# A change to a kernel

A Trainium2 kernel in Tile. Each change is traced through the code before it is run; then its result is given, and at the end why.

## The inputs

From the reference program:

~~~python
D_MODEL = 1024
BATCH = 1
SEQ = 256
DEPTH = 2
N_EVEN = (DEPTH + 1) // 2
N_ODD = DEPTH // 2
D_FF = 2816
RMS_EPS = 1e-6
MIX_WIDTH = D_MODEL
GMLP_WIDTH = MIX_WIDTH // 2
GMLP_GROUPS = 4
GMLP_GROUP_DIM = GMLP_WIDTH // GMLP_GROUPS
GMLP_CHUNK = 128
MOBA_WIDTH = MIX_WIDTH - GMLP_WIDTH
MOBA_HEAD_DIM = 128
MOBA_HEADS = MOBA_WIDTH // MOBA_HEAD_DIM
MOBA_BLOCK = 256
MOBA_TOPK = 3
MOBA_Q_CHUNK = 64
ROPE_THETA = 500000.0
ROT_DIM = MOBA_HEAD_DIM // 4
HYB_IN_WIDTH = 2 * GMLP_WIDTH + 3 * MOBA_WIDTH
CONV_WIDTH = 3
CONV_DIM = D_MODEL
NEG_INF = -1e30
kernel_name = 'hybrid_gmlp_moba_shortconv_macaron'
_drawn_inputs = setup_inputs
def setup_inputs(seed: int = 0) -> dict:
    key = jax.random.key(seed)
    ks = jax.random.split(key, 16)
    def nrm(k, shape, fan_in):
        return jax.random.normal(k, shape, jnp.float32) * (fan_in ** -0.5)
    def gain(k, shape):
        return 1.0 + 0.02 * jax.random.normal(k, shape, jnp.float32)
    return {
        'x': jax.random.normal(ks[0], (BATCH, SEQ, D_MODEL), jnp.float32),
        'positions': jnp.broadcast_to(jnp.arange(SEQ, dtype=jnp.int32)[None, :], (BATCH, SEQ)),
        'ffn_norm': gain(ks[1], (DEPTH, 2, D_MODEL)),
        'ffn_w_gate': nrm(ks[2], (DEPTH, 2, D_MODEL, D_FF), D_MODEL),
        'ffn_w_up': nrm(ks[3], (DEPTH, 2, D_MODEL, D_FF), D_MODEL),
        'ffn_w_down': nrm(ks[4], (DEPTH, 2, D_FF, D_MODEL), D_FF),
        'mix_norm': gain(ks[5], (DEPTH, D_MODEL)),
        'hyb_w_in': nrm(ks[6], (N_EVEN, D_MODEL, HYB_IN_WIDTH), D_MODEL),
        'gmlp_v_norm': gain(ks[7], (N_EVEN, GMLP_WIDTH)),
        'gmlp_w_s': nrm(ks[8], (N_EVEN, GMLP_GROUPS, GMLP_CHUNK, GMLP_CHUNK), GMLP_CHUNK),
        'gmlp_b_s': 1.0 + 0.1 * jax.random.normal(ks[9], (N_EVEN, GMLP_GROUPS, GMLP_CHUNK), jnp.float32),
        'hyb_w_out': nrm(ks[10], (N_EVEN, MIX_WIDTH, D_MODEL), MIX_WIDTH),
        'conv_w_in': nrm(ks[11], (N_ODD, D_MODEL, 3 * CONV_DIM), D_MODEL),
        'conv_w': nrm(ks[12], (N_ODD, CONV_WIDTH, CONV_DIM), CONV_WIDTH),
        'conv_w_out': nrm(ks[13], (N_ODD, CONV_DIM, D_MODEL), CONV_DIM),
        'final_norm': gain(ks[14], (D_MODEL,)),
    }
def setup_inputs(seed=0):
    import zlib
    import numpy as np
    out = dict(_drawn_inputs(seed))
    spreads = {}
    factors = {'ffn_norm': 2.903, 'gmlp_v_norm': 24.603, 'final_norm': 8.257, 'gmlp_b_s': 3.157}
    for name, (base, spread) in spreads.items():
        noise = np.random.default_rng([zlib.crc32(name.encode()), seed]).standard_normal(out[name].shape)
        drawn = base * np.exp(spread * noise) if base else spread * noise
        out[name] = jnp.asarray(drawn.astype(out[name].dtype))
    for name, factor in factors.items():
        out[name] = (out[name] * factor).astype(out[name].dtype)
    return out
~~~

## The kernel

This version passes the check below. Parts that the changes do not touch are left out, as marked.

~~~python
import math
from contextlib import ExitStack
import numpy as np
import concourse.bass as bass
import concourse.tile as tile
from concourse import mybir
from concourse._compat import with_exitstack
F32 = mybir.dt.float32
FR = mybir.dt.float32r
I32 = mybir.dt.int32
AF = mybir.ActivationFunctionType
ALU = mybir.AluOpType
AX = mybir.AxisListType
PSUM = bass.MemoryType.PSUM
P = 128
S = 256
NT = S // P
D = 1024
KB = D // P
FF = 2816
FB = FF // P
EPS = 1e-6
H = 4
# ... lines 24 to 74 stand in the diff
    def next(self, later=False):
        i = self.used
        self.used += 1
        if not later:
            self.catch_up()
        parts = self.parts.pop(i)
        return parts["whi"], parts["wlo"]
@with_exitstack
def block_kernel(ctx: ExitStack, tc: tile.TileContext, a, out):
    nc = tc.nc
    const = ctx.enter_context(tc.tile_pool(name="const", bufs=1))
    wpool = ctx.enter_context(tc.tile_pool(name="w", bufs=1))
# ... lines 87 to 136 stand in the diff
                            pattern=[[-1, P]], channel_multiplier=1)
    ones = const.tile([P, P], F32, name="ones")
    nc.vector.memset(ones, 1.0)
    causal = const.tile([P, NT * P], F32, name="causal")
# ... lines 141 to 143 left out
    warm = const.tile([P, 1], F32, name="warm")
    gains = {}
    def gain_rows(dma, sources):
        rows = act.tile([P, P], F32, tag="rows", bufs=2, name="rows")
        nc.vector.memset(rows, 0.0)
        r0 = 0
        for _, v in sources:
            dma.dma_start(rows[r0:r0 + v.shape[0]], v)
            r0 += v.shape[0]
        def columns():
            m = misc()
            nc.tensor.transpose(m[:, :P], rows, ident)
            g = const.tile([P, r0], F32, name=f"gains_{sources[0][0]}")
            nc.vector.tensor_copy(g, m[:, :r0])
            c = 0
            for name, v in sources:
                gains[name] = g[:, c:c + v.shape[0]]
                c += v.shape[0]
        return columns
    def gain(name, i):
        return gains[name][:, i:i + 1]
    def mm_t(dst, w, x, start, stop):
# ... lines 166 to 171 stand in the diff
        nc.tensor.matmul(dst[:, :S], whi, x[:, S:], start=False, stop=False, skip_group_check=True)
        nc.tensor.matmul(dst[:, :S], wlo, x[:, :S], start=False, stop=stop, skip_group_check=True)
    def mm_n(dst, x, w, start, stop):
        (whi, wlo), (xhi, xlo) = w, x
        nc.tensor.matmul(dst, xhi, whi, start=start, stop=False, skip_group_check=True)
        nc.tensor.matmul(dst, xhi, wlo, start=False, stop=False, skip_group_check=True)
        nc.tensor.matmul(dst, xlo, whi, start=False, stop=stop, skip_group_check=True)
    def rsqrt(dst, src, scale, bias=EPS):
        n = src.shape[-1]
        def tmp(name, dtype=F32):
            return act.tile([P, n], dtype, tag=f"rs_{name}{n}", bufs=1, name=f"rs_{name}")
        v, h, q, z = tmp("v"), tmp("h", I32), tmp("q"), tmp("z")
        nc.vector.tensor_scalar(v, src, scale, bias, op0=ALU.mult, op1=ALU.add)
        nc.vector.tensor_scalar(h, v.bitcast(I32), 1, None, op0=ALU.logical_shift_right)
        nc.vector.tensor_scalar(h, h, -1.0, float(0x5F1FFFF9), op0=ALU.mult, op1=ALU.add)
        y = h.bitcast(F32)
        k = 0.375
        nc.vector.scalar_tensor_tensor(q, y, -0.703952253 * k, y, op0=ALU.mult, op1=ALU.mult)
        nc.vector.tensor_tensor(q, q, v, op=ALU.mult)
        nc.vector.scalar_tensor_tensor(z, q, 0.703952253 * 2.38924456 * k, y, op0=ALU.add, op1=ALU.mult)
        nc.vector.scalar_tensor_tensor(q, z, 1.0 / (k * k), z, op0=ALU.mult, op1=ALU.mult)
        nc.vector.tensor_tensor(q, q, v, op=ALU.mult)
        nc.vector.scalar_tensor_tensor(q, q, -10.0 / 3.0, q, op0=ALU.add, op1=ALU.mult)
        nc.vector.scalar_tensor_tensor(dst, q, 5.0, z, op0=ALU.add, op1=ALU.mult)
    def rsqrt_root(dst, src, scale, bias):
        v, q, y = (act.tile([P, 1], F32, tag=f"rr_{name}", bufs=1, name=f"rr_{name}") for name in "vqy")
        nc.scalar.activation(y, src, AF.Sqrt, scale=scale, bias=bias)
        nc.vector.tensor_scalar(v, src, scale, bias, op0=ALU.mult, op1=ALU.add)
# ... lines 200 to 202 left out
        nc.vector.scalar_tensor_tensor(dst, q, 1.5, y, op0=ALU.add, op1=ALU.mult)
    def half(t, b):
        return t[:, b * S:(b + 1) * S]
    xT = [const.tile([P, 2 * S], F32, name=f"xT{c}") for c in range(KB // 2)]
    class Norm:
        def __init__(self, gain_of):
            self.gain_of = gain_of
            self.x = [None] * KB
            self.acc = act.tile([P, 2 * S], F32, tag="acc", bufs=1, name="acc")
            self.sums = self.rstd = self.rbc = None
        def parts(self, c, src):
# ... lines 214 to 217 left out
            for b in range(2):
                d = 2 * c + b
                hi, lo = half(self.x[d], 0), half(self.x[d], 1)
                nc.vector.scalar_tensor_tensor(lo, half(src, b), self.gain_of(d), hi.bitcast(F32),
                                               op0=ALU.mult, op1=ALU.subtract)
        def squares(self, c):
            if c == 0:
                nc.scalar.activation(self.acc, xT[c], AF.Square)
            else:
                sq = act.tile([P, 2 * S], F32, tag="sq", bufs=2, name="sq")
                nc.scalar.activation(sq, xT[c], AF.Square)
                nc.vector.tensor_tensor(self.acc, self.acc, sq, op=ALU.add)
            if c == KB // 2 - 1:
                self.sums = act.tile([P, S], F32, tag="sums", bufs=1, name="sums")
                nc.vector.tensor_tensor(self.sums, half(self.acc, 0), half(self.acc, 1), op=ALU.add)
        def column(self):
            m = misc()
            for t in range(NT):
                nc.tensor.matmul(m[:, t:t + 1], self.sums[:, t * P:(t + 1) * P], ones[:, :1], start=True, stop=True)
# ... lines 237 to 250 stand in the diff
            norm.parts(c, xT[c])
    def pair(t):
        return t.rearrange("p (b s) -> p b s", b=2)
    def big(name, dtype=F32):
        return act.tile([P, 2, 512], dtype, tag="h", bufs=11, name=name)
    def split(src, j, late=False):
        x = big(f"hx{j}", FR)
        hi, lo = x[:, :, :S], x[:, :, S:]
        nc.scalar.activation(hi, pair(src), AF.Copy)
        def low():
            nc.vector.tensor_tensor(lo, pair(src), hi.bitcast(F32), op=ALU.subtract)
        if late:
            W.afterwards(low)
        else:
            low()
        return [x[:, b] for b in range(2)]
    def copied(p, tag):
        r = act.tile([P, 2 * S], F32, tag=tag, bufs=2, name=tag)
        nc.scalar.activation(pair(r), p, AF.Copy)
        return r
    def added(p, tag):
        r = copied(p[:, :, S:], tag)
        nc.vector.tensor_tensor(pair(r), pair(r), p[:, :, :S], op=ALU.add)
        return r
    def by_token(x, row, tag):
        r = x if len(x.shape) == 2 else act.tile([P, 2 * S], F32, tag=tag, bufs=2, name=tag)
        nc.vector.tensor_tensor(pair(r), pair(x) if len(x.shape) == 2 else x, row.to_broadcast([P, 2, S]),
                                op=ALU.mult)
        return r
    def wcol(w, k, c):
        return w[0][:, k, c * P:(c + 1) * P], w[1][:, k, c * P:(c + 1) * P]
    def t_step(tiles, k, x, start, stop, mm=mm_t):
        for w, p in tiles:
            for b in range(2):
# ... lines 285 to 356 stand in the diff
    small = {}
    def load_small():
        small["turn"] = gain_rows(nc.sync, [
            ("mix", a["mix_norm"].rearrange("l (b p) -> (l b) p", p=P)),
            ("vn", a["gmlp_v_norm"].rearrange("l (b p) -> (l b) p", p=P)),
            ("cw", a["conv_w"].rearrange("l i (b p) -> (l i b) p", p=P))])
        pos = small["pos"] = const.tile([P, NT], I32, name="pos_i")
        nc.sync.dma_start(pos, a["positions"][0].rearrange("(t p) -> p t", p=P))
# ... lines 365 to 373 stand in the diff
                                pattern=[[0, H], [-1, P]], channel_multiplier=1)
    def v3(x):
        return x.rearrange("p (t i) -> p t i", t=NT)
    def angles():
        n = NT * HALF
        def tmp(name):
            return const.tile([P, n], F32, name=name)
        posf = const.tile([P, NT, 1], F32, name="posf")
        nc.vector.tensor_copy(posf[:, :, 0], small["pos"])
        ang, k, kh, kl = tmp("ang"), tmp("ang_k"), tmp("ang_kh"), tmp("ang_kl")
        nc.vector.tensor_tensor(v3(ang), posf.to_broadcast([P, NT, HALF]),
                                small["invf"][:, None, :].to_broadcast([P, NT, HALF]), op=ALU.mult)
# ... lines 386 to 403 left out
    def sines():
        ang, ng = small["ang"]
        sn, cs = (const.tile([P, NT * HALF], F32, name=name) for name in ("sin1", "cos1"))
        nc.scalar.activation(sn, ang, AF.Sin)
        nc.scalar.activation(cs, ng, AF.Sin)
        small["sc"] = sn, cs
    def tables():
        sn, cs = small["sc"]
        cc = const.tile([P, NT, 1, 2, HALF], F32, name="cos2")
        ss = const.tile([P, NT, 1, 2, HALF], F32, name="sin2")
        for j in range(2):
            nc.vector.tensor_copy(cc[:, :, 0, j], v3(cs))
        nc.vector.tensor_scalar(ss[:, :, 0, 0], v3(sn), -1.0, None, op0=ALU.mult)
        nc.vector.tensor_copy(ss[:, :, 0, 1], v3(sn))
        small["rot"] = cc, ss
    def turn_small():
        small["turn"]()
# ... lines 421 to 427 stand in the diff
    xin = act.tile([P, NT, D], F32, tag="xn", bufs=1, name="xin")
    x_src = a["x"][0].rearrange("(t p) d -> p t d", p=P)
    def load_x(c):
        nc.sync.dma_start(xin[:, :, c * S:(c + 1) * S], x_src[:, :, c * S:(c + 1) * S])
    load_x(0)
    for c in range(KB // 2):
        W.load_piece(0, 2 * c, 2 * c + 2)
# ... lines 435 to 441 stand in the diff
    turn()
    norm = Norm(lambda d: gain("ffn", d))
    turned = []
    def turn_x(c, p):
        for b in range(2):
            for t in range(NT):
                nc.tensor.transpose(p[:, b * S + t * P:b * S + (t + 1) * P],
                                    xin[:, t, (2 * c + b) * P:(2 * c + b + 1) * P], ident)
        turned.append(p)
    def prepare(c):
        s, e = 2 * c, 2 * c + 2
        W.high(0, s, e)
        W.low(0, s, e)
        norm.parts(c, turned[c])
        W.high(1, s, e)
        W.low(1, s, e)
    for c in range(2):
        turn_x(c, misc())
# ... lines 460 to 466 stand in the diff
                turn_x(c, p[:, c - 2])
            for c in range(2, KB // 2):
                prepare(c)
    for _ in opened:
# ... lines 471 to 489 stand in the diff
        for c in range(2):
            w = W.next()
            for kk in range(4):
                k = 4 * c + kk
                for t in range(NT):
                    mm_n(p[:, t], tuple(half(norm.x[k], j)[:, t * P:(t + 1) * P] for j in range(2)),
                         (w[0][:, kk], w[1][:, kk]), k == 0, k == KB - 1)
            if c == 0 and mid is not None:
                mid()
        return p
    def scaled(p, name, func=AF.Copy):
        r = big(name)
# ... lines 502 to 504 left out
    def rotary(xs):
        cc, ss = small["rot"]
        for t, x in enumerate(xs):
# ... lines 508 to 510 left out
            tb = act.tile([P, H, 2, HALF], F32, tag="rot_b", bufs=2, name="rot_b")
            nc.vector.tensor_tensor(ta, rot, cc[:, t].to_broadcast([P, H, 2, HALF]), op=ALU.mult)
            for j in range(2):
                nc.vector.tensor_tensor(tb[:, :, j], rot[:, :, 1 - j], ss[:, t, :, j].to_broadcast([P, H, HALF]),
                                        op=ALU.mult)
            nc.vector.tensor_tensor(rot, ta, tb, op=ALU.add)
    def heads_t(xs, name):
        r, p = big(name), ps()
        for t, x in enumerate(xs):
            for h in range(H):
                nc.tensor.transpose(p[:, t, h * P:(h + 1) * P], x[:, h * P:(h + 1) * P], ident)
        for t in range(NT):
            nc.scalar.activation(r[:, t], p[:, t], AF.Copy)
# ... lines 524 to 535 stand in the diff
        state["qt"] = heads_t(state["q"], "qT")
    vg_ps = project(take_k)
    q_t, k_t = state["qt"], heads_t(state["k"], "kT")
    vg = scaled(vg_ps, "vg", AF.Gelu_apprx_tanh)
    ssq = act.tile([P, NT], F32, tag="ssq", name="ssq")
    for t in range(NT):
        junk = act.tile([P, 512], F32, tag="ev_g", bufs=2, name="junk")
# ... lines 543 to 545 left out
    def scores():
        s0p, s1p = misc(), ps()
# ... lines 548 to 556 left out
        for pr, sp, t, n in ((pr0[:, 0], s0p, 0, 4), (pr1[:, 0], s1p[:, 0], 1, 2), (pr1[:, 1], s1p[:, 1], 1, 2)):
# ... lines 558 to 565 left out
            for h in range(n):
                nc.scalar.activation(pr[:, h], pr[:, h], AF.Exp, bias=mx[:, h:h + 1], scale=sc,
                                     accum_out=sm[:, h:h + 1])
            groups.append((t, n, pr, sm))
        r2 = act.tile([P, NT], F32, tag="vrstd", name="vrstd")
        rsqrt(r2, ssq, 1.0 / 512)
        for t in range(NT):
            nc.vector.tensor_scalar(vg[t], vg[t], r2[:, t:t + 1], None, op0=ALU.mult)
    def normalize():
        for t, n, pr, sm in groups:
# ... lines 576 to 589 stand in the diff
    v_sb = scaled(v_ps, "v")
    pt_ab, pt_c = big("pt_ab"), big("pt_c")
    pt_a = [pt_ab[:, c].rearrange("p (h k) -> p h k", h=2) for c in range(2)]
    pt_b = pt_c[:, 0].rearrange("p (h k) -> p h k", h=H)
    p = misc()
    for h in range(H):
        nc.tensor.transpose(p[:, h * P:(h + 1) * P], groups[0][2][:, h], ident)
    for c in range(2):
        nc.vector.tensor_copy(pt_a[c][:, :, :P], p[:, c * S:(c + 1) * S].rearrange("p (h k) -> p h k", h=2))
    p = ps()
# ... lines 600 to 608 left out
    def mix():
# ... lines 610 to 616 left out
                    nc.tensor.matmul(p[:, o:o + P], vg[n][:, g * P:(g + 1) * P], small["wt"][:, g],
                                     start=True, stop=True)
        for c in range(2):
            p, m = m_ps[:, c], ms[:, c]
            for b in range(2):
                g = 2 * c + b
                nc.vector.scalar_tensor_tensor(
                    half(m, b).rearrange("p (n t) -> p n t", n=NT), half(p, b).rearrange("p (n t) -> p n t", n=NT),
                    gain("vn", g), small["b"][:, g:g + 1].to_broadcast([P, NT, P]), op0=ALU.mult, op1=ALU.add)
            mixed.append(m)
    heads = []
    def attend():
        o_ps = [misc(), misc()]
        for c in range(2):
            p = o_ps[c]
            for b in range(2):
                h = 2 * c + b
                hs = slice(h * P, (h + 1) * P)
                nc.tensor.matmul(half(p, b), v_sb[0][:, hs], pt_a[c][:, b], start=True, stop=False)
# ... lines 636 to 642 stand in the diff
    nxt = Norm(lambda d: gain("ffn", KB + d))
    out_projection(cat, nxt, (0, 1, 4, 5, 6, 7, 2, 3))
    norm = nxt
    nxt = Norm(lambda d: gain("ffn", 2 * KB + d))
    ffn(norm, nxt)
    norm = nxt
    nxt = Norm(lambda d: gain("mix", KB + d))
    ffn(norm, nxt)
    norm = nxt
    conv = []
    def convolve(c, cp, xp, r2):
        z = act.tile([P, 2, S + 2], F32, tag="z", bufs=2, name="z")
# ... lines 655 to 660 left out
        for i in (1, 0):
            for b in range(2):
                d = 2 * c + b
                nc.vector.scalar_tensor_tensor(half(y, b), z[:, b, i:i + S], gain("cw", i * KB + d), half(y, b),
                                               op0=ALU.mult, op1=ALU.add)
        nc.vector.tensor_tensor(pair(y), pair(y), norm.rbc2, op=ALU.mult)
        return y
    def conv_pair():
        return t_pair(norm.x, mm=mm_s)[:, :, :S]
    first = []
    for p, tag in zip(open_pairs(norm.x, mm=mm_s), ("ev_g", "ev_u")):
        first.append(copied(p[:, :, :S], tag))
    W.catch_up()
# ... lines 674 to 679 stand in the diff
    for c in range(KB // 2):
        if c == 0:
            cn = copied(conv_pair(), "ev_g")
            W.flush()
            y = convolve(c, cp, xp, r2bc)
        nc.vector.tensor_tensor(pair(y), bp, pair(y), op=ALU.mult)
        conv += split(y, f"v{c}")
        if c < KB // 2 - 1:
            cp, xp = cn if c == 0 else conv_pair(), conv_pair()
            y = convolve(c + 1, cp, xp, r2bc)
            bp = conv_pair()
# ... lines 691 to 698 stand in the diff
    def back():
        for c in range(2):
            p2 = ps()
            for t in range(NT):
                p = p2[:, t]
                for j in range(4):
                    src = xT[2 * c + j // 2][:, (j % 2) * S + t * P:(j % 2) * S + (t + 1) * P]
                    nc.tensor.transpose(p[:, j * P:(j + 1) * P], src, ident)
# ... lines 707 to 713 stand in the diff
            mm_n(y, tuple(half(h[f], j)[:, ts_] for j in range(2)), (w[0][:, f - f0, lo:hi], w[1][:, f - f0, lo:hi]),
                 f == 0, f == FB - 1)
    def finish(y, t, lo, hi, part):
        o = xn[:, t, lo:hi]
        nc.vector.scalar_tensor_tensor(o, y, 0.5, o, op0=ALU.mult, op1=ALU.add)
        junk = act.tile([P, 512], F32, tag="ev_g", bufs=2, name="junk")
        nc.scalar.activation(junk[:, :hi - lo], o, AF.Square, accum_out=part)
    def gained(t, lo, hi):
        nc.vector.tensor_tensor(xn[:, t, lo:hi], xn[:, t, lo:hi], g_bc[:, lo:hi], op=ALU.mult)
    sums = [act.tile([P, 4], F32, tag="ssq_f", bufs=2, name=f"ssq_f{t}") for t in range(NT)]
    base = [act.tile([P, 1], F32, tag="base", bufs=2, name=f"base{t}") for t in range(NT)]
    rf = [act.tile([P, 1], F32, tag="rfin", bufs=2, name=f"rfin{t}") for t in range(NT)]
    blocks = [range(f, min(f + 4, FB)) for f in range(0, FB, 4)]
    p0, p1 = ps(), ps()
    y0 = [p0[:, t] for t in range(NT)]
# ... lines 729 to 734 stand in the diff
        w = W.next()
        if fs[0] == 0:
            for t in range(NT):
                finish(y0[t], t, 0, 512, sums[t][:, 0:1])
                nc.vector.tensor_scalar(base[t], sums[t][:, 0:1], 1.0 / D, EPS, op0=ALU.mult, op1=ALU.add)
                gained(t, 0, 512)
        for t in range(NT):
            for y, lo, hi in y1[t]:
                down(y[:, :hi - lo], w, fs[0], fs, t, lo - 512, hi - 512)
    last = [(fs, W.next()) for fs in blocks[2:]]
    for t in range(NT):
        for j, (y, lo, hi) in enumerate(y1[t]):
            y = y[:, :hi - lo]
            for fs, w in last:
                down(y, w, fs[0], fs, t, lo - 512, hi - 512)
            finish(y, t, lo, hi, sums[t][:, 1 + j:2 + j])
            if hi < D:
                nc.vector.scalar_tensor_tensor(base[t], sums[t][:, 1 + j:2 + j], 1.0 / D, base[t],
                                               op0=ALU.mult, op1=ALU.add)
                gained(t, lo, hi)
            else:
                rsqrt_root(rf[t], sums[t][:, 1 + j:2 + j], 1.0 / D, base[t])
                o = act.tile([P, 512], F32, tag="sq", bufs=2, name="out_a")
                nc.scalar.activation(o, xn[:, t, :512], AF.Copy, scale=rf[t])
                nc.sync.dma_start(out[0, t * P:(t + 1) * P, :512], o)
                o = act.tile([P, 512], F32, tag="ev_u", bufs=2, name="out_b")
# ... lines 761 to 783 left out
~~~

## The check

Each version is built for the chip and then run in the instruction-level simulator with its race detector on. The run must end, and the outputs must be finite and agree with the reference within bounds. A version can fail by a data race, a semaphore race, a deadlock, NaN or inf, wrong values, a read of memory that it has not written, or a refusal by the build. The simulator fills memory that was never written with NaN and refuses most reads of bytes that still belong to an earlier tile. Tile gives a tile its slot at its first write; tiles of one tag take their slots in the order in which the code first writes them, while other ready work may be reordered; a deadlock over slots is found when the kernel is built.

## Change 1, to the kernel above

~~~diff
--- before.py
+++ after.py
@@ -24,51 +24,69 @@
 HD = 128
 HALF = 16
 NEG = -1e30
-RAW_BUFS = 3
-W_BUFS = 4
-AHEAD = W_BUFS - 1
+RAW_BUFS = 5
+HI_BUFS = 4
+LO_BUFS = 3
+AHEAD = 3
+ORDER = "nnsnsnsnssnsnssnsnssnsnssn"
+class Item:
+    def __init__(self, loads, split, sums=(), drop=None):
+        self.loads, self.sums, self.split = loads, sums, split
+        self.drop = [split] if drop is None else drop
 class Weights:
-    def __init__(self, nc, pool, sources):
-        self.nc, self.pool, self.src = nc, pool, sources
+    def __init__(self, nc, pool, items):
+        self.nc, self.pool, self.items = nc, pool, items
+        self.src = [load for item in items for load in item.loads]
+        self.shapes = {name: tuple(src.shape) for name, src in self.src if src is not None}
         self.loaded = self.highs = self.lows = self.used = 0
         self.raw, self.parts, self.queue = {}, {}, []
+        self.free = [f"raw{i}" for i in range(RAW_BUFS)]
     def load_piece(self, i, s, e):
-        src = self.src[i]
-        _, a, b = src.shape
-        if i not in self.raw:
-            self.raw[i] = self.pool.tile([P, a, b], F32, tag="raw", bufs=RAW_BUFS, name=f"raw{i}")
+        name, src = self.src[i]
+        if name not in self.raw:
+            tag = self.free.pop(0)
+            shape = list(src.shape) if src is not None else [P, 4, 512]
+            self.raw[name] = self.pool.tile(shape, F32, tag=tag, bufs=1, name="raw"), tag
             self.loaded = i + 1
-        self.nc.sync.dma_start(self.raw[i][:, s:e], src[:, s:e])
+        if src is not None:
+            self.nc.sync.dma_start(self.raw[name][0][:, s:e], src[:, s:e])
     def load(self):
-        while self.loaded < min(len(self.src), self.lows + RAW_BUFS):
-            i = self.loaded
-            self.load_piece(i, 0, self.src[i].shape[1])
+        while self.loaded < len(self.src) and self.free:
+            src = self.src[self.loaded][1]
+            self.load_piece(self.loaded, 0, 0 if src is None else src.shape[1])
+    def tile(self, i):
+        return self.raw[self.items[i].split][0]
     def part(self, i, tag):
-        _, a, b = self.src[i].shape
         parts = self.parts.setdefault(i, {})
         if tag not in parts:
-            parts[tag] = self.pool.tile([P, a, b], FR, tag=tag, bufs=W_BUFS, name=f"{tag}{i}")
+            parts[tag] = self.pool.tile(list(self.tile(i).shape), FR, tag=tag,
+                                        bufs=HI_BUFS if tag == "whi" else LO_BUFS, name=f"{tag}{i}")
         return parts[tag]
+    def sum(self, i):
+        for dst, x, y, op in self.items[i].sums:
+            self.nc.vector.tensor_tensor(self.raw[dst][0], self.raw[x][0], self.raw[y][0], op=op)
     def high(self, i, s, e):
-        self.nc.scalar.activation(self.part(i, "whi")[:, s:e], self.raw[i][:, s:e], AF.Copy)
+        self.nc.scalar.activation(self.part(i, "whi")[:, s:e], self.tile(i)[:, s:e], AF.Copy)
         self.highs = i + 1
     def low(self, i, s, e):
-        hi, lo = self.part(i, "whi"), self.part(i, "wlo")
-        self.nc.vector.tensor_tensor(lo[:, s:e], self.raw[i][:, s:e], hi[:, s:e].bitcast(F32), op=ALU.subtract)
+        hi, lo, raw = self.part(i, "whi"), self.part(i, "wlo"), self.tile(i)
+        self.nc.vector.tensor_tensor(lo[:, s:e], raw[:, s:e], hi[:, s:e].bitcast(F32), op=ALU.subtract)
         self.lows = i + 1
-        if e == self.src[i].shape[1]:
-            del self.raw[i]
+        if e == raw.shape[1]:
+            for name in self.items[i].drop:
+                self.free.append(self.raw.pop(name)[1])
             self.load()
     def afterwards(self, fn):
         self.queue.append(fn)
     def catch_up(self):
-        n = min(len(self.src), self.used + AHEAD)
+        n = min(len(self.items), self.used + AHEAD)
         while self.highs < n:
-            self.high(self.highs, 0, self.src[self.highs].shape[1])
-        self.flush(min(len(self.src), self.used + AHEAD - 1))
+            self.sum(self.highs)
+            self.high(self.highs, 0, self.tile(self.highs).shape[1])
+        self.flush(min(len(self.items), self.used + AHEAD - 1))
     def flush(self, n=None):
         while self.lows < (self.highs if n is None else n):
-            self.low(self.lows, 0, self.src[self.lows].shape[1])
+            self.low(self.lows, 0, self.tile(self.lows).shape[1])
         queue, self.queue = self.queue, []
         for fn in queue:
             fn()
@@ -87,50 +105,78 @@
     act = ctx.enter_context(tc.tile_pool(name="act", bufs=1))
     psum = ctx.enter_context(tc.tile_pool(name="psum", bufs=1, space=PSUM))
     ctx.enter_context(tc.manual_schedule())
-    def ps():
-        return psum.tile([P, 2, 512], F32, tag="ps", bufs=3, name="ps")
-    def misc():
-        return psum.tile([P, 512], F32, tag="misc", bufs=2, name="misc")
+    turns = {"ps": 0, "m": 0}
+    def ps(i=None):
+        if i is None:
+            i = turns["ps"] = (turns["ps"] + 1) % 3
+        return psum.tile([P, 2, 512], F32, tag=f"ps{i}", bufs=1, name="ps")
+    def misc(i=None):
+        if i is None:
+            i = turns["m"] = (turns["m"] + 1) % 2
+        return psum.tile([P, 512], F32, tag=f"m{i}", bufs=1, name="misc")
     def cols(w):
         return w.rearrange("(kb p) c -> p kb c", p=P)
-    def ffn_sources(l, s, natural):
+    names = iter(range(1 << 20))
+    def chunk(src):
+        name = next(names)
+        return Item([(name, src)], name)
+    def plain_unit(g, u, c):
+        for w in (g, u):
+            for k in range(0, KB, 4):
+                yield chunk(w[:, k:k + 4, c])
+    def sum_unit(g, u, c):
+        b11, b12, b21, b22, t = (next(names) for _ in range(5))
+        lo, hi = slice(0, 4), slice(4, 8)
+        yield Item([(b11, g[:, lo, c])], b11, drop=[])
+        yield Item([(b12, u[:, lo, c]), (t, None)], t, [(t, b11, b12, ALU.subtract)])
+        yield Item([(b22, u[:, hi, c])], b11, [(b12, b12, b22, ALU.add), (b11, b11, b12, ALU.subtract)], drop=[])
+        yield Item([], b22)
+        yield Item([], b12)
+        yield Item([(b21, g[:, hi, c])], b21, drop=[])
+        yield Item([], b11, [(b11, b11, b21, ALU.add)], drop=[b11, b21])
+    def unit_cols(j):
+        return slice(256 + j * 512, 256 + (j + 1) * 512)
+    def ffn_items(l, s, natural):
         g, u, d = (cols(a[n][l, s]) for n in ("ffn_w_gate", "ffn_w_up", "ffn_w_down"))
-        for p in range(FB // 2):
-            yield g[:, :, p * 256:(p + 1) * 256]
-            yield u[:, :, p * 256:(p + 1) * 256]
+        yield chunk(g[:, :, :256])
+        yield chunk(u[:, :, :256])
+        plain = (i for j in (0, 2, 4) for i in plain_unit(g, u, unit_cols(j)))
+        sums = (i for j in (1, 3) for i in sum_unit(g, u, unit_cols(j)))
+        for c in ORDER:
+            yield next(plain if c == "n" else sums)
         if natural:
             for c in range(2):
                 for f in range(0, FB, 4):
-                    yield d[:, f:min(f + 4, FB), c * 512:(c + 1) * 512]
+                    yield chunk(d[:, f:min(f + 4, FB), c * 512:(c + 1) * 512])
         else:
             for dp in range(KB // 2):
                 for f in range(0, FB, 8):
-                    yield d[:, f:min(f + 8, FB), dp * 256:(dp + 1) * 256]
-    def all_sources():
-        yield from ffn_sources(0, 0, False)
+                    yield chunk(d[:, f:min(f + 8, FB), dp * 256:(dp + 1) * 256])
+    def all_items():
+        yield from ffn_items(0, 0, False)
         w = cols(a["hyb_w_in"][0])
         u = 0
         for c in (2, 3, 1, None, 4, None):
             if c is None:
-                yield w[:, :, u * 256:(u + 1) * 256]
+                yield chunk(w[:, :, u * 256:(u + 1) * 256])
                 u += 1
             else:
                 for k in range(0, KB, 4):
-                    yield w[:, k:k + 4, c * 512:(c + 1) * 512]
+                    yield chunk(w[:, k:k + 4, c * 512:(c + 1) * 512])
         w = cols(a["hyb_w_out"][0])
         for c in range(4):
-            yield w[:, :, c * 256:(c + 1) * 256]
-        yield from ffn_sources(0, 1, False)
-        yield from ffn_sources(1, 0, False)
+            yield chunk(w[:, :, c * 256:(c + 1) * 256])
+        yield from ffn_items(0, 1, False)
+        yield from ffn_items(1, 0, False)
         w = cols(a["conv_w_in"][0])
         for c in range(4):
             for part in (1, 2, 0):
-                yield w[:, :, part * 1024 + c * 256:part * 1024 + (c + 1) * 256]
+                yield chunk(w[:, :, part * 1024 + c * 256:part * 1024 + (c + 1) * 256])
         w = cols(a["conv_w_out"][0])
         for c in range(4):
-            yield w[:, :, c * 256:(c + 1) * 256]
-        yield from ffn_sources(1, 1, True)
-    W = Weights(nc, wpool, list(all_sources()))
+            yield chunk(w[:, :, c * 256:(c + 1) * 256])
+        yield from ffn_items(1, 1, True)
+    W = Weights(nc, wpool, list(all_items()))
     ident = const.tile([P, P], F32, name="ident")
     nc.gpsimd.memset(ident, 0.0)
     nc.gpsimd.affine_select(out=ident, in_=ident, compare_op=ALU.not_equal, fill=1.0, base=0,
@@ -166,6 +212,14 @@
         whi, wlo = w
         nc.tensor.matmul(dst, whi, x, start=start, stop=False, skip_group_check=True)
         nc.tensor.matmul(dst[:, :S], wlo, x[:, :S], start=False, stop=stop, skip_group_check=True)
+    def mm_run(dst, ws, xs, start, stop):
+        n = len(xs)
+        for k in range(0, n, 2):
+            for i in (k, k + 1):
+                nc.tensor.matmul(dst, ws[i][0], xs[i], start=start and i == 0, stop=False, skip_group_check=True)
+            for i in (k, k + 1):
+                nc.tensor.matmul(dst[:, :S], ws[i][1], xs[i][:, :S], start=False, stop=stop and i == n - 1,
+                                 skip_group_check=True)
     def mm_s(dst, w, x, start, stop):
         whi, wlo = w
         nc.tensor.matmul(dst[:, :S], whi, x[:, :S], start=start, stop=False, skip_group_check=True)
@@ -237,14 +291,17 @@
             self.rstd = act.tile([P, NT], F32, tag="rstd", bufs=1, name="rstd")
             rsqrt(self.rstd, m[:, :NT], 1.0 / D)
         def broadcast(self):
+            diag = act.tile([P, NT, P], F32, tag="diag", bufs=1, name="diag")
+            for t in range(NT):
+                nc.vector.tensor_scalar(diag[:, t], ident, self.rstd[:, t:t + 1], None, op0=ALU.mult)
             m = misc()
-            nc.tensor.matmul(m[:, :S], ones, self.sums, start=True, stop=True)
+            nc.tensor.matmul(m[:, :S], ones, diag.rearrange("p t i -> p (t i)"), start=True, stop=True)
             self.rbc = act.tile([P, 1, S], F32, tag="rbc", bufs=1, name="rbc")
-            rsqrt(self.rbc[:, 0], m[:, :S], 1.0 / D)
+            nc.scalar.activation(self.rbc[:, 0], m[:, :S], AF.Copy)
             self.rbc2 = self.rbc.to_broadcast([P, 2, S])
-    def residual(norm, y, scale, halves=2):
+    def residual(norm, y, scale):
         for c in y:
-            for b in range(halves):
+            for b in range(2):
                 nc.vector.scalar_tensor_tensor(pair(xT[c]), y[c][:, :, b * S:(b + 1) * S], scale, pair(xT[c]),
                                                op0=ALU.mult, op1=ALU.add)
         for c in y:
@@ -285,72 +342,159 @@
                 mm(p[:, b], wcol(w, k, b), x, start, stop)
     def open_pairs(xs, order=range(KB), mm=mm_t):
         tiles = [(W.next(later=i > 0), ps()) for i in range(2)]
-        W.flush()
+        W.flush(W.used + 1)
         order = list(order)
         for k in order:
             t_step(tiles, k, xs[k], k == order[0], k == order[-1], mm)
         return [p for _, p in tiles]
-    def t_pair(xs, mid=None, mm=mm_t):
+    def t_pair(xs, mid=None, mm=None):
         w, p = W.next(), ps()
         for b in range(2):
             if b and mid is not None:
                 mid()
+            if mm is None:
+                mm_run(p[:, b], [wcol(w, k, b) for k in range(len(xs))], xs, True, True)
+                continue
             for k in range(len(xs)):
                 mm(p[:, b], wcol(w, k, b), xs[k], k == 0, k == len(xs) - 1)
         return p
     def out_projection(h, norm, order):
-        ys = open_pairs(h, order, mm_s)
+        ys = open_pairs(h, order)
         W.catch_up()
-        residual(norm, dict(enumerate(ys)), 1.0, 1)
+        residual(norm, dict(enumerate(ys)), 1.0)
         done = range(2)
         for c in range(2, KB // 2):
-            y = t_pair(h, mm=mm_s)
+            y = t_pair(h)
             for d in done:
                 norm.squares(d)
-            residual(norm, {c: y}, 1.0, 1)
+            residual(norm, {c: y}, 1.0)
             done = [c]
         norm.squares(c)
+    def sums_of(norm):
+        xg = [big(f"xg{k}") for k in range(2)]
+        for d in range(KB):
+            nc.scalar.activation(xg[d // 4].rearrange("p a (b s) -> p (a b) s", b=2)[:, d % 4],
+                                 half(xT[d // 2], d % 2), AF.Copy, scale=norm.gain_of(d))
+        def x(t, k):
+            return xg[k].rearrange("p a (b s) -> p (a b) s", b=2)[:, :, t * P:(t + 1) * P]
+        tmp = [big(f"xs{i}") for i in range(2)]
+        f = [tmp[i // 2][:, i % 2].rearrange("p (b i) -> p b i", b=4) for i in range(4)]
+        nc.vector.tensor_tensor(f[0], x(1, 1), x(1, 0), op=ALU.subtract)
+        nc.vector.scalar_tensor_tensor(f[1], f[0], -1.0, x(0, 0), op0=ALU.mult, op1=ALU.subtract)
+        nc.vector.tensor_tensor(f[2], x(0, 1), f[1], op=ALU.add)
+        nc.vector.tensor_tensor(f[3], x(1, 0), x(0, 0), op=ALU.subtract)
+        parts = []
+        for i in range(4):
+            r = big(f"xp{i}", FR)
+            src = tmp[i // 2][:, i % 2]
+            nc.scalar.activation(r[:, 0], src, AF.Copy)
+            nc.vector.tensor_tensor(r[:, 1], src, r[:, 0].bitcast(F32), op=ALU.subtract)
+            parts.append([[r[:, j, k * P:(k + 1) * P] for j in range(2)] for k in range(4)])
+        return parts
     def ffn(norm, nxt, hooks=None, opened=None):
-        h = []
+        h = [None] * FB
+        later = []
         def gated(g, u):
             s, v = (by_token(x, norm.rbc, tag) for x, tag in ((g, "ev_g"), (u, "ev_u")))
             nc.scalar.activation(s, s, AF.Silu)
             nc.vector.tensor_tensor(v, s, v, op=ALU.mult)
-            h.extend(split(v, len(h), True))
-        def block_pair(p, tag):
-            if not opened or p > 3:
-                return added(t_pair(norm.x), tag)
-            y = t_pair(norm.x, mm=mm_s)[:, :, :S]
-            return copied(y, tag) if p == 1 else y
-        if opened:
-            g0, u0 = (copied(p[:, :, :S], tag) for p, tag in zip(opened, ("ev_g", "ev_u")))
-        else:
-            g0, u0 = (added(p, tag) for p, tag in zip(open_pairs(norm.x), ("ev_g", "ev_u")))
+            h[:2] = split(v, 0, True)
+        def turned(v, f):
+            def turn(q):
+                m = misc(1)
+                for b in range(2):
+                    for t in range(NT):
+                        o = (2 * q + b) * P
+                        nc.tensor.transpose(m[:, b * S + t * P:b * S + (t + 1) * P], v[t][:, o:o + P], ident)
+                h[f + 2 * q:f + 2 * q + 2] = split(m, f + 2 * q)
+            later.extend([lambda: None, lambda: turn(0), lambda: turn(1)])
+        def x_at(t, d):
+            return tuple(half(norm.x[d], j)[:, t * P:(t + 1) * P] for j in range(2))
+        def times(u, t, dst, src):
+            nc.vector.scalar_tensor_tensor(dst, u, norm.rstd[:, t:t + 1], src, op0=ALU.mult, op1=ALU.mult)
+        def silu(dst, g, t):
+            nc.scalar.activation(dst, g, AF.Silu, scale=norm.rstd[:, t:t + 1])
+        def plain(f):
+            s = []
+            for j in range(2):
+                p = ps(1 + j)
+                for i in range(2):
+                    w = W.next()
+                    for kk in range(4):
+                        for t in range(NT):
+                            mm_n(p[:, t], x_at(t, 4 * i + kk), (w[0][:, kk], w[1][:, kk]), i + kk == 0, i + kk == 4)
+                    if i and j == 0:
+                        for t in range(NT):
+                            s.append(act.tile([P, 512], F32, tag="ev_g", bufs=2, name="s"))
+                            silu(s[t], p[:, t], t)
+                    if i and j == 1:
+                        v = [act.tile([P, 512], F32, tag="ev_u", bufs=2, name="v") for t in range(NT)]
+                        for t in range(NT):
+                            times(p[:, t], t, v[t], s[t])
+                        turned(v, f)
+                    yield
+        def summed(f, xs):
+            p, b = ps(0), misc(0)
+            a, c = p[:, 0], p[:, 1]
+            r = act.tile([P, 4, 512], F32, tag="xn", bufs=1, name="r")
+            p1, q15, q16, s0 = (r[:, i] for i in range(4))
+            def product(dst, x, first, last):
+                w = W.next()
+                for kk in range(4):
+                    mm_n(dst, x(kk), (w[0][:, kk], w[1][:, kk]), first and kk == 0, last and kk == 3)
+            def add(dst, x, y):
+                nc.vector.tensor_tensor(dst, x, y, op=ALU.add)
+            product(a, lambda k: x_at(0, k), True, True)
+            nc.scalar.activation(p1, a, AF.Copy)
+            yield
+            product(c, lambda k: xs[0][k], True, True)
+            add(q15, p1, c)
+            yield
+            product(b, lambda k: xs[1][k], True, True)
+            add(q16, p1, b)
+            yield
+            product(c, lambda k: xs[2][k], False, True)
+            add(q16, q16, c)
+            yield
+            product(b, lambda k: xs[3][k], False, True)
+            add(q15, q15, b)
+            yield
+            product(a, lambda k: x_at(0, 4 + k), False, True)
+            silu(s0, a, 0)
+            times(q16, 0, q16, s0)
+            yield
+            product(b, lambda k: x_at(1, 4 + k), False, True)
+            add(p1, p1, b)
+            silu(p1, p1, 1)
+            times(q15, 1, q15, p1)
+            turned([q16, q15], f)
+            yield
+        ps_pairs = opened or open_pairs(norm.x)
+        xs = sums_of(norm)
+        g0, u0 = (added(p, tag) for p, tag in zip(ps_pairs, ("ev_g", "ev_u")))
         W.catch_up()
-        for p in range(1, FB // 2):
-            g = block_pair(p, "ev_g")
-            if p == 1:
-                if opened:
-                    W.flush()
-                norm.broadcast()
-                if not opened:
-                    gated(g0, u0)
-            u = block_pair(p, "ev_u")
-            if p == 1 and opened:
-                W.flush()
-                gated(g0, u0)
-            gated(g, u)
-            if hooks and p in hooks:
-                hooks[p]()
+        norm.column()
+        norm.broadcast()
+        gated(g0, u0)
+        steps = {"n": (i for j in (0, 2, 4) for i in plain(2 + 4 * j)),
+                 "s": (i for j in (1, 3) for i in summed(2 + 4 * j, xs))}
+        for i, kind in enumerate(ORDER):
+            next(steps[kind])
+            if later:
+                later.pop(0)()
+            if hooks and i in hooks:
+                hooks[i]()
         if nxt is None:
-            return h
+            return h, later
         for c in range(KB // 2):
             y = ps()
             for f0 in range(0, FB, 8):
                 w = W.next()
                 for b in range(2):
-                    for f in range(f0, min(f0 + 8, FB)):
-                        mm_t(y[:, b], wcol(w, f - f0, b), h[f], f == 0, f == FB - 1)
+                    if later:
+                        later.pop(0)()
+                    n = min(8, FB - f0)
+                    mm_run(y[:, b], [wcol(w, i, b) for i in range(n)], h[f0:f0 + n], f0 == 0, f0 + n == FB)
             residual(nxt, {c: y}, 0.5)
             nxt.squares(c)
         return None
@@ -365,9 +509,9 @@
         invf = small["invf"] = const.tile([P, HALF], F32, name="invf")
         nc.sync.dma_start(invf, bass.AP(tensor=a["inv_freq"].tensor, offset=a["inv_freq"].offset,
                                         ap=[[0, P], [1, HALF]]))
-        w_s = small["w"] = const.tile([P, H, P], F32, name="w_s")
+        w_s = small["w"] = act.tile([P, H, P], F32, tag="sq", bufs=2, name="w_s")
         nc.sync.dma_start(w_s, a["gmlp_w_s"][0].rearrange("g t s -> t g s"))
-        b_bc = small["b"] = const.tile([P, H, P], F32, name="b_bc")
+        b_bc = small["b"] = act.tile([P, H, P], F32, tag="z", bufs=2, name="b_bc")
         nc.sync.dma_start(b_bc, bass.AP(tensor=a["gmlp_b_s"].tensor, offset=a["gmlp_b_s"].offset,
                                         ap=[[0, P], [P, H], [1, P]]))
         nc.gpsimd.affine_select(out=w_s, in_=w_s, compare_op=ALU.is_ge, fill=0.0, base=0,
@@ -421,7 +565,7 @@
         wp = misc()
         for g in range(H):
             nc.tensor.transpose(wp[:, g * P:(g + 1) * P], small["w"][:, g], ident)
-        w_t = small["wt"] = const.tile([P, H, P], F32, name="w_t")
+        w_t = small["wt"] = act.tile([P, H, P], F32, tag="z", bufs=2, name="w_t")
         nc.scalar.activation(w_t.rearrange("p g t -> p (g t)"), wp, AF.Copy)
     turn = gain_rows(nc.scalar, [("ffn", a["ffn_norm"].rearrange("l s (b p) -> (l s b) p", p=P))])
     nc.scalar.activation(warm, ones[:, :1], AF.Silu)
@@ -435,7 +579,7 @@
         for j in ((1,), (2, 3), (), ())[c]:
             load_x(j)
         W.load_piece(1, 2 * c, 2 * c + 2)
-    W.load_piece(2, 0, KB)
+    W.load_piece(2, 0, 4)
     m = misc()
     for _ in range(6):
         nc.tensor.matmul(m[:, :P], ones, ones, start=True, stop=True)
@@ -460,7 +604,7 @@
         prepare(c)
     opened = [(tuple(W.part(i, tag) for tag in ("whi", "wlo")), ps()) for i in range(2)]
     for k in range(KB):
-        t_step(opened, k, norm.x[k], k == 0, k == KB - 1, mm_s)
+        t_step(opened, k, norm.x[k], k == 0, k == KB - 1)
         if k == 1:
             p = ps()
             for c in range(2, KB // 2):
@@ -471,19 +615,18 @@
         W.next(later=True)
     for c in (2, 3):
         nc.vector.tensor_copy(xT[c], turned[c])
-    W.high(2, 0, KB)
-    W.low(2, 0, KB)
+    W.high(2, 0, 4)
+    W.low(2, 0, 4)
     for c in (0, 1):
         nc.scalar.activation(xT[c], turned[c], AF.Copy)
     for c in range(KB // 2):
         norm.squares(c)
-    W.high(3, 0, KB)
-    W.low(3, 0, KB)
+    W.high(3, 0, 4)
     def start_hybrid():
         sines()
         turn_small()
     nxt = Norm(lambda d: gain("mix", d))
-    ffn(norm, nxt, {5: load_small, 7: angles, 8: start_hybrid, 9: tables}, [p for _, p in opened])
+    ffn(norm, nxt, {8: load_small, 15: angles, 20: start_hybrid, 21: tables}, [p for _, p in opened])
     norm = nxt
     def project(mid=None):
         p = ps()
@@ -524,12 +667,12 @@
         return [r[:, t] for t in range(NT)]
     q_ps = project()
     norm.column()
+    norm.broadcast()
     state = {}
     def take_q():
         state["q"] = scaled(q_ps, "q")
         rotary(state["q"])
     k_ps = project(take_q)
-    norm.broadcast()
     def take_k():
         state["k"] = scaled(k_ps, "k")
         rotary(state["k"])
@@ -576,14 +719,13 @@
             nc.vector.reciprocal(sm[:, :n], sm[:, :n])
             nc.vector.tensor_tensor(pr, pr, sm[:, :n, None].to_broadcast([P, n, (t + 1) * P]), op=ALU.mult)
     def gate(p):
-        u = act.tile([P, 2 * S], F32, tag="ev_u", bufs=2, name="u")
-        nc.vector.tensor_tensor(pair(u), p[:, :, :S], norm.rbc2, op=ALU.mult)
+        u = by_token(added(p, "ev_u"), norm.rbc, "ev_u")
         nc.scalar.activation(u, u, AF.Gelu_apprx_tanh)
         return u
     def gated(c, u):
         nc.vector.tensor_tensor(mixed[c], mixed[c], u, op=ALU.mult)
         return split(mixed[c], f"c{c}")
-    u_ps = t_pair(norm.x, scores, mm=mm_s)
+    u_ps = t_pair(norm.x, scores)
     u0 = gate(u_ps)
     normalize()
     v_ps = project()
@@ -636,7 +778,7 @@
                 nc.tensor.matmul(p[:, b * S + P:(b + 1) * S], v_sb[1][:, hs], pt_b[:, h], start=False, stop=True)
         for c in range(2):
             heads.extend(split(o_ps[c], f"c{c + 2}"))
-    u_ps = t_pair(norm.x, mix, mm=mm_s)
+    u_ps = t_pair(norm.x, mix)
     cat = gated(0, u0)
     attend()
     cat += gated(1, gate(u_ps)) + heads
@@ -674,6 +816,7 @@
     cp, xp = first[0], pair(first[1])
     bp = pair(copied(conv_pair(), "ev_u"))
     W.flush()
+    norm.column()
     norm.broadcast()
     r2bc = act.tile([P, S], F32, tag=f"rs_v{S}", bufs=1, name="r2bc")[:, None, :]
     nc.vector.tensor_tensor(r2bc, norm.rbc, norm.rbc, op=ALU.mult)
@@ -691,8 +834,7 @@
     nxt = Norm(lambda d: gain("ffn", 3 * KB + d))
     out_projection(conv, nxt, range(KB))
     norm = nxt
-    xn = act.tile([P, NT, D], F32, tag="xn", bufs=1, name="xn")
-    g_bc = const.tile([P, D], F32, name="g_bc")
+    g_bc = act.tile([P, D], F32, tag="gb", bufs=1, name="g_bc")
     def load_final():
         nc.sync.dma_start(g_bc, bass.AP(tensor=a["final_norm"].tensor, offset=a["final_norm"].offset,
                                         ap=[[0, P], [1, D]]))
@@ -707,7 +849,9 @@
             for t in range(NT):
                 p = p2[:, t]
                 nc.vector.tensor_copy(xn[:, t, c * 512:(c + 1) * 512], p)
-    h = ffn(norm, None, {3: load_final, 5: back})
+    h, later = ffn(norm, None, {8: load_final})
+    xn = act.tile([P, NT, D], F32, tag="xn", bufs=1, name="xn")
+    back()
     def down(y, w, f0, fs, t, lo, hi):
         ts_ = slice(t * P, (t + 1) * P)
         for f in fs:
@@ -729,6 +873,8 @@
     for fs in blocks:
         w = W.next()
         for t in range(NT):
+            if later:
+                later.pop(0)()
             down(y0[t], w, fs[0], fs, t, 0, 512)
     y1 = [[(p1[:, 0], 512, 1024)], [(misc(), 512, 768), (misc(), 768, 1024)]]
     for fs in blocks[:2]:
~~~

### Trace

1. Hunks in order.
- `Weights`: named raw tiles on tags raw0 to raw4 (bufs=1 each), `whi` bufs 4, `wlo` bufs 3, plus items with sums and drops.
- `ps`/`misc`: tags ps0 to ps2 and m0, m1, one slot each, rotating or named.
- Sources become items, with `sum_unit` and `ORDER`.
- `mm_run`; `broadcast` through `diag`; `residual` always adds two halves.
- `open_pairs`, `t_pair`, `out_projection`: full three-product form.
- `sums_of` and the rewritten `ffn` (`plain`, `summed`, `turned`, `later`), with tags h, xn, ev_g, ev_u.
- `w_s` moves to tag sq; `b_bc` and `w_t` move to tag z.
- Opening loads of 4 rows; new hook indices; moved `broadcast`.
- `g_bc` on tag gb; `xn` allocated after `ffn`; `later` drained in the `down` loop.

2. PSUM space: ps0 to ps2 hold 4 KiB each, six banks, and m0, m1 hold 2 KiB each. That is eight banks, which the Trainium skill's PSUM page gives as the whole. It fits.

3. `ORDER` by index: n at 0,1,3,5,7,10,12,15,17,20,22,25, which is 12 (three `plain` of 4). s at 2,4,6,8,9,11,13, then 14,16,18,19,21,23,24, which is 14 (two `summed` of 7). Items and consumers agree in count.

4. Can a sum run before its raw tile is loaded, or exhaust five tags? At the `t` item b11, b12, t and two n chunks are held: five. `t` drops at its low. At the b22 item b11, b12, b22 and two n chunks are held. Loads go in item order, so a missing name is not met. The overwrite `(b11, b11, b12, SUBTRACT)` comes two sum items after the low of the first b11, since lows trail highs by one item. Closed.

5. Tag h, bufs=11. `sums_of` takes xg 2, xs 2, xp 4; xg and xs end there. xp lives until product `xs[3]` of the second `summed`, index 21. hx tiles: 1 from `gated`, then turns at 6, 7, 14, 15, 17, 18, so 7 by index 18. At most 7 + 4 = 11, which fits. The next hx comes at 25, after xp. Closed.

6. `h` indices: plain writes 2-5, 10-13, 18-21; summed writes 6-9, 14-17. On leaving the loop `later` is [turn(1) of f=14, None, turn(0), turn(1) of f=18]. In the non-natural down loop pops precede the slices: two pops before f0=8 and two more before f0=16. The f0=8 slice needs up to h[15], written at 25. Nothing is None when read.

7. Tags sq and z. `w_s` is written at hook 8 and last read by `turn_small` at 20; no `squares` call falls between. `b_bc` and `w_t` hold both z slots until `mix`; `convolve` allocates z afterwards. No cycle there.

8. Tag xn, bufs=1: `r = act.tile([P, 4, 512], F32, tag="xn", bufs=1, name="r")`. The first `summed` ends at index 13 with `turned([q16, q15], f)`, where both are views of its r. `later` gains [None, turn(0), turn(1)]. Index 13 pops None. Index 14 first runs `next(steps["s"])`: the second `summed` allocates its r and issues `nc.scalar.activation(p1, a, AF.Copy)`, the first write of the new r. Only after it does `later.pop(0)()` issue turn(0), which reads the old r; turn(1) comes at 15.

9. Can that write go through? The one xn slot is freed only after the transposes of turn(0) and turn(1). turn(0) transposes into m1, then `split` issues an ACT copy of m1, behind the p1 copy on ACT. turn(1) also takes `misc(1)`, so it needs m1 freed by that ACT copy. The Trainium skill's PSUM page states that the ScalarE queue is strict FIFO. The chain is: p1 copy waits for turn(1), turn(1) waits for the turn(0) copy, and that copy sits behind the p1 copy. In code order this is a cycle. The kernel enters `tc.manual_schedule()`, which points to code order; only moving the turn(0) copy ahead of the p1 copy would open it.

10. m0 and the rotating `misc()`. Starting from turns["m"]=0, the calls take: warm-up 1, `turn()` 0, `turn_x` 1 and 0, `norm.column()` 1, `norm.broadcast()` 0. Hook 20 calls `turn_small`: `small["turn"]()` takes 1, then `wp = misc()` takes 0. Lines 386 to 403 are left out, but by their place in `angles` they show no sign of a PSUM tile.

11. Who holds m0 at index 20? The second `summed` has `b = misc(0)`, first written at 18 (its third step), accumulated again at 21 and last read at 24 by `add(p1, p1, b)`. The transposes into wp need m0 free, yet they are issued at 20, ahead of the b products of 21 and 24 on the same TensorE queue. The skill's page has matmuls start and complete in program order. This is a second cycle in code order: wp waits for b's release, and b's remaining products sit behind wp. The weight transposes and products are independent in data, so with wp on the one m0 slot again only reordering avoids it.

12. A third place is the final layer: `back()` writes `xn`, tag xn, while turn(1) of f=14 still has to read r in the `down` loop. Per engine this one resolves: the transposes of turn(1) follow those of `back` on TensorE, m1 is freed by the split issued at 25, and the first weights are already split. It waits, but forms no cycle across engine queues.

13. `broadcast`: `diag` scaled by `rstd` needs `column` first. The hybrid call, the conv call and `ffn` all call `column` before `broadcast`. `ones` times a diagonal spreads rstd by token. Closed.

14. Weighing: slots, indices, `h` order and weight tags close. Two slot waits in `ffn` of the first layer close on themselves in code order: r on xn at index 14, and wp on m0 at index 20. The xn one is met first and recurs in every `ffn`. Memory is not corrupted, because Tile makes the later tile wait. The likely end is a slot deadlock found when the kernel is built. The remaining doubt is whether the scheduler moves the later ready copies and products ahead.

Verdict before the run: it deadlocks (chance of passing: 27 in 100).

### Result

The version deadlocked.

~~~text
DeadlockException: Deadlock detected!
Tile r_747 (needed by I-766, InstActivation from kernel.py::448) is waiting for a slot of tag 'xn' of pool 'act' (bufs=1); all of that tag's slots are held by r_418.
Tile raw_781 (needed by I-782, InstDMACopy from kernel.py::52) is waiting for a slot of tag 'raw2' of pool 'w' (bufs=1); all of that tag's slots are held by raw_678.
Tile misc_811 (needed by I-812, InstMatmult from kernel.py::408) is waiting for a slot of tag 'm1' of pool 'psum' (bufs=1); all of that tag's slots are held by misc_767.
If the tiles on a line above must be live at the same time, raise bufs= for their tag or give some of them another tag.
  line 926, in kernel: with tile.TileContext(nc) as tc:
~~~

## Trying a fix

Steps 8 and 9 found it: r_747 is the second unit's r, I-766 its p1 copy, r_418 the old r; misc_811 is turn(1), misc_767 turn(0). The raw2 line follows from that stall. Both turns must precede the new r. Steps 11 and 12 name the places mended alongside.

~~~diff
--- before.py
+++ after.py
@@ -198,5 +198,5 @@
             r0 += v.shape[0]
         def columns():
-            m = misc()
+            m = misc(1)
             nc.tensor.transpose(m[:, :P], rows, ident)
             g = const.tile([P, r0], F32, name=f"gains_{sources[0][0]}")
@@ -435,4 +435,6 @@
                     yield
         def summed(f, xs):
+            while later:
+                later.pop(0)()
             p, b = ps(0), misc(0)
             a, c = p[:, 0], p[:, 1]
@@ -563,5 +565,5 @@
     def turn_small():
         small["turn"]()
-        wp = misc()
+        wp = misc(1)
         for g in range(H):
             nc.tensor.transpose(wp[:, g * P:(g + 1) * P], small["w"][:, g], ident)
@@ -852,4 +854,5 @@
     h, later = ffn(norm, None, {8: load_final})
     xn = act.tile([P, NT, D], F32, tag="xn", bufs=1, name="xn")
+    later.pop(0)()
     back()
     def down(y, w, f0, fs, t, lo, hi):
~~~

Every reader of the old r now precedes the first write of the next xn tile, in the loop and before back(). Both small transposes use m1, free at index 20, so b keeps m0. Draining at 14 gives five hx tiles plus four xp, within 11. Later misc() parity shifts, harmless where each tile is read before its tag returns. Left-out lines and bounds not yet exercised remain the risk. Chance of passing: 77 in 100.

The patched version deadlocked.

~~~text
DeadlockException: Deadlock detected!
Tile wlo189_7241 (needed by I-7242, InstTensorTensor from kernel.py::73) is waiting for a slot of tag 'wlo' of pool 'w' (bufs=3); all of that tag's slots are held by wlo186_7149, wlo187_7199, wlo188_7239.
If the tiles on a line above must be live at the same time, raise bufs= for their tag or give some of them another tag.
  line 929, in kernel: with tile.TileContext(nc) as tc:
~~~

### A second try, on top of the first

The run shows the first faults gone: xn and m1 are no longer named, and a fault they hid shows. The message names four wlo tiles, 186 to 189, for LO_BUFS = 3. Items per ffn before its down weights are 2 + 26 = 28, so the last ffn's follow 150 + 28 = 178; its second column half is 184 to 189. `blocks[:2]` consumes 184 and 185. Then `last = [(fs, W.next()) for fs in blocks[2:]]` takes all four of 186 to 189 before any down product reads one. I-7242 writes wlo189, while the releases of the other three come after that list. The change's cut from W_BUFS = 4 to LO_BUFS = 3 set this off. The repair must hold at most three items: consume 186 in the loop. A fourth slot would cost SBUF and undo the cut.

~~~diff
--- before.py
+++ after.py
@@ -881,5 +881,5 @@
             down(y0[t], w, fs[0], fs, t, 0, 512)
     y1 = [[(p1[:, 0], 512, 1024)], [(misc(), 512, 768), (misc(), 768, 1024)]]
-    for fs in blocks[:2]:
+    for fs in blocks[:3]:
         w = W.next()
         if fs[0] == 0:
@@ -891,5 +891,5 @@
             for y, lo, hi in y1[t]:
                 down(y[:, :hi - lo], w, fs[0], fs, t, lo - 512, hi - 512)
-    last = [(fs, W.next()) for fs in blocks[2:]]
+    last = [(fs, W.next()) for fs in blocks[3:]]
     for t in range(NT):
         for j, (y, lo, hi) in enumerate(y1[t]):
~~~

The list now holds 187, 188 and 189, exactly three wlo slots; the products that read 186 are issued before the low of 189. The whi tiles 186 to 189 fit four slots. Each output still accumulates the same products in the same block order, with start and stop set by f. The build reached the last item, so later deadlocks are few; the race detector and the bounds on values have not yet spoken. Chance of passing: 84 in 100.

The patched version passed the check.

The run confirms the patched order and the count of three; it was not run on a chip. The first run cleared xn. The patch cures both faults for the check. At index 14 one item's spacing between the turns is given up. No run tested the m0 edits or the early pop before `back()` alone; by step 12 that pop only adds order. "Both turns must precede the new r" is too strong: by the printed order turn(0) before I-766 would do, though that was not run. The second try's "must hold at most three items" is too strong as well. The ring needs the order of the readers too: with `for t in range(NT)` outside `for fs, w in last`, the t = 0 products read item 189 before the t = 1 products make the last read of 186, for which the low of 189 waits.

## Why change 1 failed

A tile's first write waits for the last use of the tile that holds its slot. It closes a ring when that use needs, directly or through other engines, the write itself or work standing behind it on the same engine, where the order on that engine is fixed, as `tc.manual_schedule()` fixes it here. Late readers alone need not deadlock, as step 12 argues for `back()`. Before the change `ffn` had no `r` on tag xn, and a tile took whichever of the two slots of tag `misc` was free.

The second fault is the same rule: the low of 189 waits for the last read of 186, and that read stands on TensorE behind a product that needs the low of 189. A list of `W.next()` results that is filled before any product reads it, and is then read whole once per output, may hold no more items than the tag has slots. `W_BUFS = 4` protected the list of four before.

On a chip. The build stops while the instructions are being ordered, so no program exists and nothing reaches a chip.

The trace in hindsight. The forecast was right, by the true cause: steps 8 and 9 decided it, and the message confirms xn and m1.

Step 14 is false where it says "weight tags close". `blocks` has 6 entries, so `blocks[2:]` held four `wlo` tiles against `LO_BUFS = 3`; the first try's run showed that this deadlocks too, and the patched version holds three.

The m0 fault of step 11 recounts as stated (b live 18 to 24, wp at 20), and the patched version lacks it through `misc(1)`; it was not run alone. Step 10 leaned on left-out lines. The doubt about reordering is settled against it for xn.

To carry over. When a change interleaves generators and defers readers through a queue, check for each one-slot tag that the old tile's last reader is issued before the next tile's first write, or else needs neither that write nor anything that stands behind it on its engine. Where a buffer count drops, recount every list that holds several `W.next()` results at once.
